# Scheduling and buffer-placement pass over the fused layer: input gain row, first-tile statistics, V evacuation, forget-gate pacing, Strassen operand preparation and the start of the down projection

A Trainium2 kernel in Tile, reviewed for correctness before it was run.

## The reference

~~~python
import jax, jax.numpy as jnp
from jax import lax
import numpy as np
D_MODEL = 1024
BATCH = 1
SEQ = 512
DEPTH = 1
CONV_CH = D_MODEL // 2
CONV_WIDTH = 31
N_HEADS = 8
HEAD_DIM = 64
ATTN_WIDTH = N_HEADS * HEAD_DIM
D_FF = ((8 * D_MODEL // 3 + 255) // 256) * 256
Q_BLOCK = 128
EPS = 1e-6
COL_SIZES = (2 * CONV_CH,
             ATTN_WIDTH,
             ATTN_WIDTH,
             ATTN_WIDTH,
             N_HEADS,
             D_MODEL,
             D_MODEL)
IN_COLS = sum(COL_SIZES)
COL_SPLITS = tuple(int(s) for s in np.cumsum(COL_SIZES)[:-1])
kernel_name = "hybrid_conformer_conv_fox_attention_swiglu"
def rmsnorm(x, g):
    xf = x.astype(jnp.float32)
    inv = lax.rsqrt(jnp.mean(xf * xf, axis=-1, keepdims=True) + EPS)
    return (xf * inv).astype(x.dtype) * g
def layernorm(x, g, b):
    xf = x.astype(jnp.float32)
    mu = jnp.mean(xf, axis=-1, keepdims=True)
    var = jnp.mean(jnp.square(xf - mu), axis=-1, keepdims=True)
    return ((xf - mu) * lax.rsqrt(var + EPS)).astype(x.dtype) * g + b
def causal_depthwise_conv(a, w, b):
    out = lax.conv_general_dilated(
        a, w[:, None, :], window_strides=(1,), padding=[(CONV_WIDTH - 1, 0)],
        dimension_numbers=("NWC", "WIO", "NWC"), feature_group_count=CONV_CH)
    return out + b
def conformer_conv_branch(a_in, w_dw, b_dw, g_ln, b_ln, w_out):
    a = a_in[..., :CONV_CH] * jax.nn.sigmoid(a_in[..., CONV_CH:])
    a = causal_depthwise_conv(a, w_dw, b_dw)
    a = jax.nn.silu(layernorm(a, g_ln, b_ln))
    return a @ w_out
def forgetting_attention(q, k, v, f_logit, b_forget, g_q, g_k):
    B, S, _ = q.shape
    nb = S // Q_BLOCK
    def heads(t, g):
        t = t.reshape(B, S, N_HEADS, HEAD_DIM)
        if g is not None:
            t = rmsnorm(t, g)
        return t.transpose(0, 2, 1, 3)
    qh, kh, vh = heads(q, g_q), heads(k, g_k), heads(v, None)
    log_f = jax.nn.log_sigmoid(f_logit.astype(jnp.float32) + b_forget.astype(jnp.float32))
    c = jnp.cumsum(log_f, axis=1).transpose(0, 2, 1)
    scale = HEAD_DIM ** -0.5
    q_blocks = qh.reshape(B, N_HEADS, nb, Q_BLOCK, HEAD_DIM).transpose(2, 0, 1, 3, 4)
    c_blocks = c.reshape(B, N_HEADS, nb, Q_BLOCK).transpose(2, 0, 1, 3)
    k_pos = jnp.arange(S)
    def one_block(args):
        qi, ci, i = args
        s = jnp.einsum("bhqd,bhkd->bhqk", qi, kh).astype(jnp.float32) * scale
        s = s + ci[..., :, None] - c[:, :, None, :]
        q_pos = i * Q_BLOCK + jnp.arange(Q_BLOCK)
        s = jnp.where(k_pos[None, :] <= q_pos[:, None], s, -jnp.inf)
        p = jax.nn.softmax(s, axis=-1).astype(vh.dtype)
        return jnp.einsum("bhqk,bhkd->bhqd", p, vh)
    out = lax.map(one_block, (q_blocks, c_blocks, jnp.arange(nb)))
    return out.transpose(1, 0, 3, 2, 4).reshape(B, S, ATTN_WIDTH)
def setup_inputs(seed: int = 0) -> dict:
    key = jax.random.key(seed)
    ks = jax.random.split(key, 20)
    f32 = jnp.float32
    def nrm(k, shape, fan_in):
        return jax.random.normal(k, shape, f32) * fan_in ** -0.5
    def gain(k, shape):
        return 1.0 + 0.02 * jax.random.normal(k, shape, f32)
    return {
        "x": jax.random.normal(ks[0], (BATCH, SEQ, D_MODEL), f32),
        "g_mix": gain(ks[1], (DEPTH, D_MODEL)),
        "w_in": nrm(ks[2], (DEPTH, D_MODEL, IN_COLS), D_MODEL),
        "b_forget": jax.random.uniform(ks[3], (DEPTH, N_HEADS), f32, 2.0, 5.0),
        "w_dw": nrm(ks[4], (DEPTH, CONV_WIDTH, CONV_CH), CONV_WIDTH),
        "b_dw": 0.02 * jax.random.normal(ks[5], (DEPTH, CONV_CH), f32),
        "g_conv_ln": gain(ks[6], (DEPTH, CONV_CH)),
        "b_conv_ln": 0.02 * jax.random.normal(ks[7], (DEPTH, CONV_CH), f32),
        "w_conv_out": nrm(ks[8], (DEPTH, CONV_CH, D_MODEL), CONV_CH),
        "g_q": gain(ks[9], (DEPTH, HEAD_DIM)),
        "g_k": gain(ks[10], (DEPTH, HEAD_DIM)),
        "w_attn_out": nrm(ks[11], (DEPTH, ATTN_WIDTH, D_MODEL), ATTN_WIDTH),
        "w_out": nrm(ks[12], (DEPTH, D_MODEL, D_MODEL), D_MODEL),
        "g_ffn": gain(ks[13], (DEPTH, D_MODEL)),
        "w_ffn_in": nrm(ks[14], (DEPTH, D_MODEL, 2 * D_FF), D_MODEL),
        "w_ffn_out": nrm(ks[15], (DEPTH, D_FF, D_MODEL), D_FF),
    }
def reference(x, g_mix, w_in, b_forget, w_dw, b_dw, g_conv_ln, b_conv_ln, w_conv_out,
              g_q, g_k, w_attn_out, w_out, g_ffn, w_ffn_in, w_ffn_out):
    for l in range(DEPTH):
        h = rmsnorm(x, g_mix[l])
        proj = h @ w_in[l]
        a_in, q, k, v, f_logit, gate_a, gate_b = jnp.split(proj, COL_SPLITS, axis=-1)
        y_conv = conformer_conv_branch(a_in, w_dw[l], b_dw[l], g_conv_ln[l],
                                       b_conv_ln[l], w_conv_out[l])
        y_attn = forgetting_attention(q, k, v, f_logit, b_forget[l], g_q[l], g_k[l]) @ w_attn_out[l]
        merged = jax.nn.sigmoid(gate_a) * y_conv + jax.nn.sigmoid(gate_b) * y_attn
        x = x + merged @ w_out[l]
        h2 = rmsnorm(x, g_ffn[l])
        gu = h2 @ w_ffn_in[l]
        x = x + (jax.nn.silu(gu[..., :D_FF]) * gu[..., D_FF:]) @ w_ffn_out[l]
    return x
_drawn_inputs = setup_inputs
def setup_inputs(seed=0):
    import zlib
    import numpy as np
    out = dict(_drawn_inputs(seed))
    spreads = {}
    factors = {'g_mix': 5.522,
     'b_dw': 10.492,
     'g_conv_ln': 20.209,
     'b_conv_ln': 48.698,
     'g_q': 8.0,
     'g_k': 8.0,
     'g_ffn': 10.351}
    for name, (base, spread) in spreads.items():
        noise = np.random.default_rng([zlib.crc32(name.encode()), seed]).standard_normal(out[name].shape)
        drawn = base * np.exp(spread * noise) if base else spread * noise
        out[name] = __import__('jax').numpy.asarray(drawn.astype(out[name].dtype))
    for name, factor in factors.items():
        out[name] = (out[name] * factor).astype(out[name].dtype)
    return out
~~~

## The kernel before

This version passed the check below.

Parts that the change does not touch are left out, as marked.

~~~python
from contextlib import ExitStack, contextmanager
import concourse.bass as bass
import concourse.tile as tile
from concourse import mybir
from concourse._compat import with_exitstack
from concourse.masks import make_causal_mask, make_identity, make_upper_triangular
F32 = mybir.dt.float32
F32R = mybir.dt.float32r
BF16 = mybir.dt.bfloat16
AF = mybir.ActivationFunctionType
ALU = mybir.AluOpType
AX = mybir.AxisListType
P = 128
S = 512
NT = S // P
D = 1024
KT = D // P
CC = 512
NJ = CC // P
CW = 31
H = 8
HD = 64
AW = H * HD
DFF = 2816
NF = DFF // P
EPS = 1e-6
NEG = -1e30
A1, A2, Q0, K0, V0, GA0, GB0 = 0, 512, 1024, 1536, 2048, 2568, 3592
@with_exitstack
def hybrid_layer(ctx, tc, x, g_mix, w_in, b_forget, w_dw, b_dw, g_ln, b_ln, w_conv_out,
                 g_q, g_k, w_attn_out, w_out, g_ffn, w_ffn_in, w_ffn_out, out):
    nc = tc.nc
    A, G = nc.scalar, nc.gpsimd
# ... lines 34 to 36 left out
    keep = ctx.enter_context(tc.tile_pool(name="keep", bufs=1))
    wp = ctx.enter_context(tc.tile_pool(name="wp", bufs=2))
    big = ctx.enter_context(tc.tile_pool(name="big", bufs=1))
    sm = ctx.enter_context(tc.tile_pool(name="sm", bufs=4))
    ps = ctx.enter_context(tc.tile_pool(name="ps", bufs=4, space=bass.MemoryType.PSUM))
    side = tc.alloc_tile_pool(name="side", bufs=1, side="right", reuse_waits="tile")
    ctx.enter_context(tc.manual_schedule())
    def acc(n=512):
        return ps.tile([P, n], F32, tag="acc", name="acc")
    def mx(n=512):
        return ps.tile([P, n], F32, tag="mx", name="mx")
    def slot(dt=F32, name="s2"):
        return big.tile([P, 542], dt, tag="s2", bufs=26, name=name)
    def g8(dt=F32, name="g8"):
        return side.tile([P, 4, 512], dt, tag="g8", bufs=5, name=name)
    def x4(dt=F32, name="x4"):
        return big.tile([P, D], dt, tag="x4", bufs=4, name=name)
    def wk(dt=F32, name="wk"):
        return big.tile([P, 512], dt, tag="wk", bufs=4, name=name)
    def split(hi, lo, src):
        A.copy(hi, src)
        V.tensor_tensor(lo, src, hi.bitcast(F32), op=ALU.subtract)
# ... lines 59 to 98 left out
    class Clocked:
        def __init__(self, engine, adds):
            self.engine, self.adds = engine, adds
        def __getattr__(self, name):
            f = getattr(self.engine, name)
            def call(out, *args, **kw):
                n = 1
                for d in out.shape[1:]:
# ... lines 107 to 109 left out
            return call
    def v_adds(name, n, args):
        if name in ("tensor_reduce", "bn_stats"):
            n = 512
        Line.ve_adds((66 + n * (8 if name == "reciprocal" else 1)) / 0.96 + 20)
    def t_adds(name, n, args):
        if name == "transpose":
            Line.pe_adds(56 if args[0].dtype == F32R else 107)
        else:
            Line.pe_adds(max(n / 2.4, 107) if args[0].dtype == F32R else n / 0.6)
    V, T = Clocked(nc.vector, v_adds), Clocked(nc.tensor, t_adds)
# ... lines 121 to 136 left out
    RAW = 3
    by_dma = [*range(gq[0], gg[0][0]), *range(gg[1][0], gg[-1][-1] + 1)]
    loaded, ready = [], []
    def halves(d):
        return [(0, d["c0"])] + ([(d["n"], d["pair"])] if d["pair"] is not None else [])
    def w_rows(d, c0):
        rows = d["w"][d["k0"] * P:(d["k0"] + d["nk"]) * P, :].rearrange("(k p) c -> p k c", p=P)
        return rows[:, :, c0:c0 + d["n"]]
    def load(i):
        while len(loaded) <= min(i, len(plan) - 1):
            d = plan[len(loaded)]
            n = d["n"]
            cols = n * (1 if d["pair"] is None else 2)
            raw = wp.tile([P, d["nk"], cols], F32, tag="raw", bufs=RAW, name="wraw")
            for at, c0 in halves(d):
                nc.sync.dma_start(raw[:, :, at:at + n], w_rows(d, c0))
            loaded.append(raw)
    def prepare(i):
        while len(ready) <= min(i, len(plan) - 1):
            load(len(ready))
            raw = loaded[len(ready)]
            loaded[len(ready)] = None
            hi = wp.tile(list(raw.shape), F32R, tag="whi", bufs=3, name="whi")
            lo = wp.tile(list(raw.shape), F32R, tag="wlo", bufs=3, name="wlo")
            A.copy(hi, raw)
            if len(ready) in by_dma:
                d = plan[len(ready)]
                A.activation(lo, raw, AF.Copy, scale=-1.0)
                for at, c0 in halves(d):
                    G.dma_start(lo[:, :, at:at + d["n"]], w_rows(d, c0), accum_op=ALU.add)
            else:
                V.tensor_tensor(lo, raw, hi.bitcast(F32), op=ALU.subtract)
            ready.append((hi, lo))
    def chunk(i):
# ... lines 171 to 174 left out
    def mm3(o, l_hi, l_lo, r_hi, r_lo, first, last):
        T.matmul(o, l_hi, r_hi, start=first, stop=False)
        T.matmul(o, l_hi, r_lo, start=False, stop=False)
        T.matmul(o, l_lo, r_hi, start=False, stop=last)
    def t_block(o, ch, col, r_of, k_end, passes=(0, 1, 2), by_k=True):
        hi, lo, k0, nk = ch
        if by_k and passes == (0, 1, 2):
            order = [(kk, p) for kk in range(nk) for p in passes]
        else:
            order = [(kk, p) for p in passes for kk in range(nk)]
        for kk, p in order:
# ... lines 186 to 199 left out
    def n_group(group, l_of, done, tail=1, accs=acc):
# ... lines 201 to 216 left out
        chs = [ready[i] + (plan[i]["k0"], plan[i]["nk"]) for i in last]
        todo = [(t, ch) for t in range(NT) for ch in chs]
        for t, ch in todo:
            one(ch, t)
            if t == NT - 1 and (tail == 1 or ch is not chs[-1]):
                prepare(last[0] + 3 + [c is ch for c in chs].index(True))
            if ch is chs[-1]:
                done(t, bank[t])
            Line.tick()
    def gain_row(g, queue):
        rows = [slot(name="grow")[0:1, :512] for _ in range(2)]
        for c, r_ in enumerate(rows):
            queue.dma_start(r_, g[:, c * 512:(c + 1) * 512])
        return rows
    def gain_bcast(row, bank):
        res = []
        for c in range(2):
            b_ = bank()
            T.matmul(b_, onesr.bitcast(F32)[0:1, :], row[c], start=True, stop=True)
            res.append(b_)
        return res
    xt = [x4(name=f"x{t}") for t in range(NT)]
    def load_x(t, queues):
        for c, queue in zip((0, 512), queues):
            queue.dma_start(xt[t][:, c:c + 512], x[t * P:(t + 1) * P, c:c + 512])
    load_x(0, (nc.sync, A))
    load_x(1, (nc.sync, A))
    row = gain_row(g_mix, nc.sync)
    onesr = keep.tile([P, P], F32R, name="onesr")
    V.memset(onesr.bitcast(F32), 1.0)
    ident = keep.tile([P, P], F32, name="ident")
    make_identity(nc, ident)
    nhalf = keep.tile([P, 32], F32, name="nhalf")
    V.memset(nhalf, -0.5)
    load(1)
    load_x(2, (nc.sync, nc.sync))
    load_x(3, (nc.sync, nc.sync))
    load(2)
    g_ps = gain_bcast(row, acc)
    hT_hi = side.tile([P, KT, S], F32R, name="hT_hi")
    hT_lo = side.tile([P, KT, S], F32R, name="hT_lo")
    def rstd(ss, scale, n=1):
        ms = sm.tile([P, n], F32, tag=f"ms{n}", bufs=4 if n == 1 else 2, name="ms")
        V.tensor_scalar(ms, ss, scale, EPS, op0=ALU.mult, op1=ALU.add)
        return power(ms, n)
    def power(ms, n=1):
        r = sm.tile([P, n], F32, tag=f"rs{n}", bufs=4 if n == 1 else 2, name="rs")
# ... lines 264 to 267 left out
    def mean_sq(dst, tl, c):
        junk = wk(BF16, name="junk")
        A.activation(junk, half(tl, c), AF.Square, scale=D ** -0.5, accum_out=dst[:, c:c + 1])
    def rstd2(ms2):
        ms = sm.tile([P, 1], F32, tag="ms1", name="ms")
        V.scalar_tensor_tensor(ms, ms2[:, 0:1], EPS, ms2[:, 1:2], op0=ALU.add, op1=ALU.add)
        return power(ms)
    def x_stats(t, on_both=False):
        ms2 = sm.tile([P, 2], F32, tag="ms2", name="ms2")
        mean_sq(ms2, xt[t], 0)
        if on_both:
            xh = half(xt[t], 1)
            V.tensor_tensor_reduce(wk(name="junk_v"), xh, xh, 1.0 / D, 0.0, op0=ALU.mult, op1=ALU.add,
                                   accum_out=ms2[:, 1:2])
        else:
            mean_sq(ms2, xt[t], 1)
        return rstd2(ms2)
    def transpose4(src):
        pt = mx()
        for k in range(4):
            T.transpose(pt[:, k * P:(k + 1) * P], src[:, k * P:(k + 1) * P], ident)
        return pt
    def to_hT(t, c, pt, hi, lo):
        split(hi[:, c * 4:c * 4 + 4, t * P:(t + 1) * P], lo[:, c * 4:c * 4 + 4, t * P:(t + 1) * P],
              pt.rearrange("p (k c) -> p k c", c=P))
    def x_scale(t, c, inv):
        V.scalar_tensor_tensor(half(xt[t], c), half(xt[t], c), inv, g_ps[c], op0=ALU.mult, op1=ALU.mult)
    def x_rest(t):
        for c in range(2):
            x_scale(t, c, inv[t])
        yield 3
        for c in range(2):
            to_hT(t, c, transpose4(half(xt[t], c)), hT_hi, hT_lo)
    apad = [None] * NJ
    def conv_in(j, p1, p2, c0=0, n=S):
        sg = wk(name="sg")
        A.activation(sg[:, :n], p2, AF.Sigmoid)
        V.tensor_tensor(apad[j][:, 30 + c0:30 + c0 + n], p1, sg[:, :n], op=ALU.mult)
    for j in range(NJ):
        apad[j] = slot(name=f"apad{j}")
        G.memset(apad[j][:, :30], 0.0)
    def first_pairs(groups, r_hi, r_lo, late, done, early=None):
        (a0, a1), (b0, b1) = groups
        def ahead(i):
# ... lines 312 to 315 left out
        for i, hf in ((a0, 0), (a1, 0), (b0, 0), (a0, 1), (a1, 1), (b0, 1), (b1, 0), (b1, 1)):
            if i in (a0, b0):
                banks[i, hf] = [(mx if (i, hf) == (b0, 1) else acc)(256) for _ in range(2)]
            bank = banks[i - plan[i]["k0"] // 4, hf]
            cs = slice(hf * 256, hf * 256 + 256)
# ... lines 321 to 326 left out
            if (i, hf) == (a0, 0):
                passes = (1, 2)
                for s in range(2):
                    t_block(bank[s], ch, s * P, r_of, KT - 1, (0,))
                if early:
                    early()
            if (i, hf) == (a1, 0):
                ahead(b0)
            for s in range(2):
                t_block(bank[s], ch, s * P, r_of, KT - 1, passes, by_k=hf == 1)
                if s and hf and i < b1:
                    ahead(b1 + (a0, a1, b0).index(i))
                if s and i in (a1, b1):
                    done(i == b1, bank, hf * 256, 256)
                Line.tick()
    inv = [x_stats(0, True), None, None, None]
    x_scale(0, 0, inv[0])
    pt0 = [transpose4(half(xt[0], 0))]
    inv[1] = x_stats(1, True)
    x_scale(1, 0, inv[1])
    x_scale(0, 1, inv[0])
    pt0.append(transpose4(half(xt[0], 1)))
    x_scale(1, 1, inv[1])
    to_hT(0, 0, pt0[0], hT_hi, hT_lo)
    pt1 = transpose4(half(xt[1], 0))
    prepare(0)
    to_hT(1, 0, pt1, hT_hi, hT_lo)
    to_hT(0, 1, pt0[1], hT_hi, hT_lo)
    def x_second():
        pt = transpose4(half(xt[1], 1))
        prepare(1)
        ms2 = sm.tile([P, 2], F32, tag="ms2", name="ms2")
        mean_sq(ms2, xt[2], 0)
        to_hT(1, 1, pt, hT_hi, hT_lo)
        mean_sq(ms2, xt[2], 1)
        inv[2] = rstd2(ms2)
        inv[3] = x_stats(3)
    x_th = [Line.spawn(x_rest(t), t - 2) for t in (2, 3)]
    first_pairs(ga1[:2], hT_hi, hT_lo, lambda: Line.join(*x_th),
                lambda j, bank, c0, n: conv_in(j, bank[0], bank[1], c0, n), x_second)
    identr = side.tile([P, P], F32R, name="identr")
    A.copy(identr, ident)
    prm_n = big.tile([34, CC], F32, tag="wk", bufs=4, name="prm_n")
    G.dma_start(prm_n[:CW, :], w_dw[0])
# ... lines 371 to 373 left out
    gqk = side.tile([P, 2, HD], F32, name="gqk")
    G.dma_start(gqk[:, 0, :], g_q.broadcast_to([P, HD]))
    G.dma_start(gqk[:, 1, :], g_k.broadcast_to([P, HD]))
    bf = side.tile([P, H], F32, name="bf")
    G.dma_start(bf, b_forget.broadcast_to([P, H]))
    tri = big.tile([P, P], F32, tag="wk", bufs=4, name="tri")
    make_upper_triangular(nc, tri, 1.0, diag=True)
    mask = side.tile([P, S], F32, name="mask")
    G.memset(mask, 0.0)
    make_causal_mask(nc, mask[:, 384:512], NEG)
    trir = side.tile([P, P], F32R, name="trir")
    prm = side.tile([P, NJ, 34], F32, name="prm")
# ... lines 386 to 390 left out
    V.tensor_copy(prm.rearrange("p j c -> p (j c)"), pp[:, :NJ * 34])
    A.copy(trir, tri)
    V.tensor_tensor(gqk[:, 0, :], gqk[:, 0, :], gqk[:, 1, :], op=ALU.mult)
    V.tensor_scalar(gqk[:, 0, :], gqk[:, 0, :], HD ** -0.5, None, op0=ALU.mult)
    cv = [slot(name=f"cv{j}") for j in range(NJ)]
    def conv():
        for js in ((0, 1), (2, 3)):
            for tap in range(CW):
                for j in js:
                    yield False
                    if tap == 0:
                        V.tensor_scalar(cv[j][:, :S], apad[j][:, 0:S], prm[:, j, 0:1], prm[:, j, CW:CW + 1],
                                        op0=ALU.mult, op1=ALU.add)
                    else:
                        V.scalar_tensor_tensor(cv[j][:, :S], apad[j][:, tap:tap + S], prm[:, j, tap:tap + 1],
                                               cv[j][:, :S], op0=ALU.mult, op1=ALU.add)
    Line.filler = conv()
    def conv_done(s, bank):
# ... lines 409 to 411 left out
    def qk_done(dst):
        def done(t, b):
            A.copy(dst[:, t, :], b)
        return done
    def qk_norm(dst, gain):
        ssh = sm.tile([P, NT * H], F32, tag="ssh", bufs=2, name="ssh")
        for t in range(NT):
            sq = wk(name="sq")
            A.activation(sq, dst[:, t, :], AF.Square)
            yield 1
            V.tensor_reduce(ssh[:, t * H:(t + 1) * H], sq.rearrange("p (h d) -> p h d", d=HD), axis=AX.X, op=ALU.add)
        inv = rstd(ssh, 1.0 / HD, NT * H)
        yield 8
        for t in range(NT):
            d3 = dst[:, t, :].rearrange("p (h d) -> p h d", d=HD)
            V.tensor_tensor(d3, d3, inv[:, t * H:(t + 1) * H].unsqueeze(2).to_broadcast([P, H, HD]), op=ALU.mult)
            if gain is not None:
                yield 1
                G.tensor_tensor(d3, d3, gain.unsqueeze(1).to_broadcast([P, H, HD]), op=ALU.mult)
            yield 1
    qn, kn = g8(name="qn"), g8(name="kn")
    n_group(gq, h_l, qk_done(qn))
    qn_th = Line.spawn(qk_norm(qn, gqk[:, 0, :]))
    n_group(gk, h_l, qk_done(kn))
    kn_th = Line.spawn(qk_norm(kn, None))
    vv = [[slot(F32R, "vv") for _ in range(2)] for _ in range(NT)]
    v4 = lambda t, g: vv[t][g][:, :512].rearrange("p (q b s d) -> p q b s d", b=2, s=2, d=HD)
    fz = side.tile([P, NT, H], F32, name="fz")
    def v_done(g):
        def done(t, b):
            raw = wk(name="v")
            n = 256 + H * g
            A.copy(raw[:, :n], b[:, :n])
            if g == 1:
                V.tensor_tensor(fz[:, t, :], raw[:, 256:256 + H], bf, op=ALU.add)
            src = raw[:, :256].rearrange("p (q b d) -> p q b d", b=2, d=HD)
            for odd in range(2):
                A.copy(v4(t, g)[:, :, odd, odd, :], src[:, :, odd, :])
            for odd in range(2):
                G.tensor_tensor(v4(t, g)[:, :, odd, 1 - odd, :], src[:, :, odd, :],
                                v4(t, g)[:, :, odd, odd, :].bitcast(F32), op=ALU.subtract)
        return done
    c_q = side.tile([P, NT, H, 2], F32R, name="c_q")
    c_k = side.tile([P, NT, H, 2], F32R, name="c_k")
    def forget():
        scr, scr_r = wk(name="scr"), wk(F32R, name="scr_r")
        part = lambda tl, i: tl[:, i * NT * H:(i + 1) * NT * H].rearrange("p (t h) -> p t h", h=H)
        az, e, t1, t2, sr, lf, pre, c_n = (part(scr, i) for i in range(8))
        V.tensor_scalar(az, fz, -1.0, None, op0=ALU.mult)
        V.tensor_tensor(az, az, fz, op=ALU.max)
        A.activation(e, az, AF.Exp, scale=-1.0)
        yield 2
        V.tensor_scalar(az, fz, 0.0, None, op0=ALU.min)
        V.tensor_scalar(t1, e, 2.0, None, op0=ALU.add)
        V.reciprocal(t1, t1)
        V.tensor_tensor(t1, t1, e, op=ALU.mult)
        V.tensor_tensor(t2, t1, t1, op=ALU.mult)
        V.tensor_scalar(sr, t2, 1.0 / 15, None, op0=ALU.mult)
        for n in (13, 11, 9, 7, 5, 3):
            V.scalar_tensor_tensor(sr, sr, 1.0 / n, t2, op0=ALU.add, op1=ALU.mult)
        V.scalar_tensor_tensor(sr, sr, 1.0, t1, op0=ALU.add, op1=ALU.mult)
        V.scalar_tensor_tensor(lf, sr, -2.0, az, op0=ALU.mult, op1=ALU.add)
        V.memset(pre[:, 0, :], 0.0)
        for t in range(1, NT):
            V.tensor_tensor(pre[:, t, :], pre[:, t - 1, :], lf[:, t - 1, :], op=ALU.add)
        lf_hi, lf_lo, pr_hi, pr_lo = (part(scr_r, i) for i in range(4))
        split(lf_hi, lf_lo, lf)
        split(pr_hi, pr_lo, pre)
        yield 7
        co = mx()[:, :NT * H]
        fl2 = lambda a_: a_.rearrange("p t h -> p (t h)")
        T.matmul(co, trir, fl2(lf_hi), start=True, stop=False)
        T.matmul(co, trir, fl2(lf_lo), start=False, stop=False)
        T.matmul(co, onesr, fl2(pr_hi), start=False, stop=False)
        T.matmul(co, onesr, fl2(pr_lo), start=False, stop=True)
        V.tensor_copy(c_n, co.rearrange("p (t h) -> p t h", h=H))
        split(c_q[:, :, :, 0], c_q[:, :, :, 1], c_n)
        V.tensor_scalar(c_k, c_q.bitcast(F32), -1.0, None, op0=ALU.mult)
    n_group(gv[0], h_l, v_done(1))
    fg_th = Line.spawn(forget())
    n_group(gv[1], h_l, v_done(0))
    sq_t, sk_t = [], []
    for i in range(2):
        a_ = side.tile([P, NT, 196], F32R, name=f"sq{i}")
        b_ = side.tile([P, NT, 132], F32R, name=f"sk{i}")
        G.memset(a_.bitcast(F32)[:, :, 194:196], 1.0)
        G.memset(b_.bitcast(F32)[:, :, 128:130], 1.0)
        sq_t.append(a_)
        sk_t.append(b_)
    OT = [None] * 4
    def h_split(h):
        hs = slice(h * HD, (h + 1) * HD)
        sq, sk = sq_t[h % 2], sk_t[h % 2]
        A.copy(sk[:, :, 64:128], kn[:, :, hs])
        A.copy(sq[:, :, 0:64], qn[:, :, hs])
        A.copy(sq[:, :, 64:128], sq[:, :, 0:64].bitcast(F32))
        G.tensor_tensor(sk[:, :, 0:64], kn[:, :, hs], sk[:, :, 64:128].bitcast(F32), op=ALU.subtract)
        G.tensor_tensor(sq[:, :, 128:192], qn[:, :, hs], sq[:, :, 0:64].bitcast(F32), op=ALU.subtract)
    def h_aug(h):
        G.tensor_copy(sq_t[h % 2][:, :, 192:194], c_q[:, :, h, :].bitcast(F32))
        G.tensor_copy(sk_t[h % 2][:, :, 130:132], c_k[:, :, h, :].bitcast(F32))
    def h_tr(src, c0, n, copy):
        pt = mx()
        for t in range(NT):
            T.transpose(pt[:n, t * P:(t + 1) * P].bitcast(F32R), src[:, t, c0:c0 + n], identr)
        o = slot(F32R, "qkt")
        copy(o[:n, :S], pt[:n, :])
        return o
    where = {0: (0, 0), 1: (1, 0), 2: (2, 0), 3: (2, 256)}
    def h_scores(ops):
# ... lines 522 to 525 left out
        for i in (3, 2, 0, 1):
            n = (i + 1) * P
            o = 384 if i == 0 else 0
            qs = slice(i * P, n)
            sp[i] = banks[i][:, o:o + n]
            T.matmul(sp[i], q1[:, qs], k1[:, :n], start=True, stop=False)
            T.matmul(sp[i], q2[:68, qs], k2[:68, :n], start=False, stop=True)
        probs = {}
        nms = {}
        rs_ = {}
        for i in (3, 2, 1, 0):
            n = (i + 1) * P
            pr = wk(name="p")
            nm = sm.tile([P, 1], F32, tag="nm", name="nm")
            V.tensor_tensor_reduce(pr[:, :n], sp[i], mask[:, 512 - n:], -1.0, 3.0e38,
                                   op0=ALU.add, op1=ALU.min, accum_out=nm)
            rsum = sm.tile([P, 1], F32, tag="rsum", name="rsum")
            A.activation(pr[:, :n], pr[:, :n], AF.Exp, bias=nm, scale=-1.0, accum_out=rsum)
            probs[i] = pr
            rs_[i] = rsum
        for i in (3, 2, 1, 0):
            n = (i + 1) * P
            rinv = sm.tile([P, 1], F32, tag="rinv", name="rinv")
# ... lines 549 to 564 left out
    def h_out(h, banks):
        pv = mx()
        todo = [(kb, 0) for kb in range(NT)] + [(kb, 1) for kb in reversed(range(NT))]
        for kb, w in todo:
            b_, o = where[kb]
            part_ = banks[b_][w]
            n = S - kb * P
            first, last = (kb, w) == todo[0], (kb, w) == todo[-1]
            lv = vv[kb][h // 4][:, (h % 4) * P:(h % 4 + 1) * P]
            T.matmul(pv[:, kb * P:], lv, part_[:, o:o + n], start=first, stop=last)
        if h % 2 == 0:
            OT[h // 2] = big.tile([P, 2, S], F32R, tag="x4", bufs=4, name="OT")
        rs = slice((h % 2) * HD, (h % 2 + 1) * HD)
        rl = slice((1 - h % 2) * HD, (2 - h % 2) * HD)
        o_ = wk(name="o")
        A.copy(o_[rs, :], pv[rl, :])
        V.tensor_tensor(o_[rs, :], pv[rs, :], o_[rs, :], op=ALU.add)
        A.copy(OT[h // 2][rs, 0, :], o_[rs, :])
# ... lines 583 to 627 left out
    def conv_norm():
# ... lines 629 to 634 left out
        for t in range(NT):
# ... lines 636 to 638 left out
            st = sm.tile([P, 6], F32, tag="bst", name="bst")
            V.bn_stats(st, pt)
            mv = sm.tile([P, 2], F32, tag="mv", name="mv")
# ... lines 642 to 648 left out
        for j in range(NJ):
# ... lines 650 to 656 left out
            yield 1
    while Line.filler and not next(Line.filler, True):
        pass
    Line.filler = None
# ... lines 661 to 666 left out
    def m_split(g, s, hi, lo):
        A.copy(hi[:, :S], gate[0, g][:, s, :])
        yield 1 + g
        V.tensor_tensor(lo[:, :S], gate[0, g][:, s, :], hi[:, :S].bitcast(F32), op=ALU.subtract)
    def yc_done(g):
        def done(s, bank):
            V.tensor_tensor(gate[0, g][:, s, :], bank[s], gate[0, g][:, s, :], op=ALU.mult)
            (V if g else G).tensor_tensor(gate[0, g][:, s, :], gate[0, g][:, s, :], gate[1, g][:, s, :], op=ALU.add)
            hi, lo = slot(F32R, "mhi"), slot(F32R, "mlo")
            merged.append((hi, lo))
# ... lines 677 to 682 left out
    for g in range(2):
        t_group(gya[g], cols4, ot_r, ya_done(g), before=lambda i: Line.join(att_th) if i == gya[0][1] else None)
    Line.join(sig_th, ln_th)
    row = gain_row(g_ffn, G)
    Line.spawn(gate_sigmoid(0))
    for g in range(2):
# ... lines 689 to 695 left out
    ms2 = [sm.tile([P, 2], F32, tag="ms2", name="ms2") for _ in range(NT)]
    norm_th = [None] * NT
    def o_done(c):
        def done(t, b):
            V.tensor_tensor(half(x1[t], c), half(x1[t], c), b, op=ALU.add)
            mean_sq(ms2[t], x1[t], c)
            if c == 0 and t == 2:
                Line.spawn(gain2(), 4)
            if c == 1:
                norm_th[t] = Line.spawn(norm2(t), 1, order=-t)
        return done
    def gain2():
        for b_ in gain_bcast(row, mx):
            g_bc2.append(slot(name="gffn")[:, :S])
            A.copy(g_bc2[-1], b_)
        yield 0
    m_l = lambda k, t: (merged[k][0][:, t * P:(t + 1) * P], merged[k][1][:, t * P:(t + 1) * P])
    Line.join(*m_ths)
    side.release()
    side = tc.alloc_tile_pool(name="ffn", bufs=1, side="right", reuse_waits="tile")
    KH = KT // 2
    NP = NF // 2
    def f4(dt=F32, name="f4"):
        return side.tile([P, KH, 256], dt, tag="f4", bufs=22, name=name)
    op_n = [0]
    def wp4(dt=F32R, name="wo"):
        tag = ("raw", "whi", "wlo")[op_n[0] % 3]
        op_n[0] += 1
        return wp.tile([P, KH, 256], dt, tag=tag, bufs=3, name=name)
    def raw4(dt=F32R, name="wo"):
        return wp.tile([P, KH, 256], dt, tag="raw", bufs=3, name=name)
    def w_quarter(m, u, c):
        c0 = u * DFF + m * 256
        return w_ffn_in[c * 512:(c + 1) * 512, c0:c0 + 256].rearrange("(k p) c -> p k c", p=P)
    WHERE = {"A11": (0, 0), "A12": (0, 1), "A21": (1, 0), "A22": (1, 1)}
    wq = {}
    def f_load(m, key):
        if m >= NP:
            return
        wq[m, key] = t = f4(name="w" + key)
        nc.sync.dma_start(t, w_quarter(m, *WHERE[key]))
    def f_sum(m, key):
        if key == "S1":
            wq[m, key] = f4(name="wS1")
            V.tensor_tensor(wq[m, key], wq[m, "A21"], wq[m, "A22"], op=ALU.add)
            return
        a, b, o = {"S2": ("S1", "A11", "A11"), "S3": ("A11", "A21", "A21"), "S4": ("A12", "A11", "A12")}[key]
        V.tensor_tensor(wq[m, o], wq[m, a], wq[m, b], op=ALU.subtract)
    SRC = {1: "A11", 2: "A12", 3: "A12", 4: "A22", 5: "S1", 6: "A11", 7: "A21"}
    ops_ = {}
    def w_neg(m, p, alloc=wp4):
        lo = alloc(F32R, "wl")
        ops_[m, p] = [None, lo]
        A.activation(lo, wq[m, SRC[p]], AF.Copy, scale=-1.0)
        G.dma_start(lo, w_quarter(m, *WHERE[SRC[p]]), accum_op=ALU.add)
    def w_hi(m, p, alloc=wp4):
        hi = alloc(F32R, "wh")
        A.copy(hi, wq[m, SRC[p]])
        ops_.setdefault((m, p), [None, None])[0] = hi
    def w_lo(m, p, alloc=wp4):
# ... lines 756 to 760 left out
    for m in range(2, NP):
        if m + 1 < NP:
            seq += [(m, 5), (m, 6), (m + 1, 1), (m, 7), (m + 1, 2), (m, 4), (m, 3)]
        else:
            seq += [(m, 6), (m, 5), (m, 7), (m, 3), (m, 4)]
    at = {s_: n for n, s_ in enumerate(seq)}
    NS = len(seq)
    todo = [[] for _ in range(NS)]
    def plan_for(m, p, lead, fn, *args):
        if (m, p) in at:
            todo[max(at[m, p] - lead, 0)].append((fn, args))
    B11, B21, B22, T1, T2, T3, T4 = range(7)
    B_OF = {1: B11, 2: B21, 3: B22, 4: T4, 5: T1, 6: T2, 7: T3}
    bop = {}
    def b_op(q):
        if q not in bop:
            bop[q] = f4(F32R, "bh"), f4(F32R, "bl")
        return bop[q]
# ... lines 779 to 783 left out
    def norm2(t):
        inv = rstd2(ms2[t])
        yield 1
        hh = [wk(name="h2"), wk(name="h2")]
        th, pos = divmod(t, 2)
        cs = slice(pos * P, pos * P + P)
        def scale(c):
            V.scalar_tensor_tensor(hh[c], half(x1[t], c), inv, g_bc2[c], op0=ALU.mult, op1=ALU.mult)
        def turn(c):
            pt = transpose4(hh[c])
            h_raw[t, c] = k4(slot(name="hr"))
            A.copy(h_raw[t, c], k4(pt))
        def b_hi(q, src):
            A.copy(b_op(q)[0][:, :, cs], src)
        def b_lo(q, src):
            hi, lo = b_op(q)
            V.tensor_tensor(lo[:, :, cs], src, hi[:, :, cs].bitcast(F32), op=ALU.subtract)
        def sub(o, a, b):
            V.tensor_tensor(o, a, b, op=ALU.subtract)
# ... lines 803 to 837 left out
    X, Y, Z = {}, {}, {}
    def product(m, p):
# ... lines 840 to 846 left out
        elif p == 5:
            Y[m] = mx()
        o = Z[m] if p == 2 else Y[m] if p in (3, 5) else X[m]
        for f in range(2):
            fs = slice(f * P, f * P + P)
            for w in range(3):
                for k in range(KH):
                    first = new and f + w + k == 0
                    T.matmul(o[:, f * 256:f * 256 + 256], (hi, hi, lo)[w][:, k, fs], (bh, bl, bh)[w][:, k, :],
                             start=first, stop=w == 2 and k == KH - 1, skip_group_check=not (new and f == 0))
    c11, c12, c22 = {}, {}, {}
    def combine(m, p):
        if p == 1:
            c11[m] = wk(name="c11")
            A.copy(c11[m], X[m])
        elif p == 2:
            V.tensor_tensor(c11[m], Z[m], c11[m], op=ALU.add)
            A.activation(c11[m], c11[m], AF.Silu)
        elif p == 5:
            c22[m] = slot(name="c22")[:, :S]
            A.copy(c22[m], Y[m])
        elif p == 6:
            c12[m] = wk(name="c12")
            A.copy(c12[m], X[m])
        elif p == 7:
            V.tensor_tensor(c22[m], X[m], c22[m], op=ALU.add)
        elif p == 4:
            for i in range(2):
# ... lines 875 to 877 left out
                V.tensor_tensor(act[2 * m + i][:, :256], c11[m][:, hs], X[m][:, hs], op=ALU.mult)
        elif p == 3:
            V.tensor_tensor(c12[m], Y[m], c12[m], op=ALU.add)
            A.activation(c12[m], c12[m], AF.Silu)
            for i in range(2):
                if act[2 * m + i] is None:
                    act[2 * m + i] = slot(name="act")[:, :S]
                hs = slice(i * 256, i * 256 + 256)
                V.tensor_tensor(act[2 * m + i][:, 256:], c12[m][:, hs], c22[m][:, hs], op=ALU.mult)
    def prep_first():
        yield 0
        for m, p in ((0, 1), (0, 2), (1, 1), (1, 2)):
            w_hi(m, p, f4)
            w_lo(m, p, f4)
            yield 2
        for m in range(2):
            for key in ("S1", "S3", "S2", "S4"):
                f_sum(m, key)
                yield 1
    def prep_5():
        yield 0
        w_hi(0, 5, raw4)
        w_lo(0, 5, raw4)
    def one(n):
        product(*seq[n])
        combine(*seq[n])
    down, acts = {}, {}
    def d_rows(k):
        return w_ffn_out[k * P:(k + 1) * P, :]
    def down_load(k):
        if k < NF:
            raw = wp.tile([P, D], F32, tag="raw", bufs=3, name="wd")
            nc.sync.dma_start(raw, d_rows(k))
            down[k] = raw
    def down_split(k):
        if k < NF:
            raw = down[k]
            hi = wp.tile([P, D], F32R, tag="whi", bufs=3, name="wdh")
            lo = wp.tile([P, D], F32R, tag="wlo", bufs=3, name="wdl")
            split(hi, lo, raw)
            down[k] = hi, lo
    def act_split(k):
        if k < NF:
            hi, lo = f4(F32R, "ah"), f4(F32R, "al")
            hi, lo = (t.rearrange("p k c -> p (k c)")[:, :S] for t in (hi, lo))
            split(hi, lo, act[k])
            acts[k] = hi, lo
    for m in range(NP):
        if m > 1:
            plan_for(m, 2, 5, w_neg, m, 2)
            plan_for(m, 2, 2, w_hi, m, 2)
            plan_for(m, 1, 2, w_hi, m, 1)
            plan_for(m, 1, 2, w_lo, m, 1)
        plan_for(m, 4, 5, w_neg, m, 4)
        plan_for(m, 4, 2, w_hi, m, 4)
        if m > 1:
            plan_for(m, 5, 4, f_sum, m, "S1")
            plan_for(m, 5, 4, f_sum, m, "S3")
            plan_for(m, 5, 3, f_sum, m, "S2")
            plan_for(m, 5, 3, f_sum, m, "S4")
        for p in (5, 6, 7, 3):
            if (m, p) != (0, 5):
                lead = 3 if at[m, p] < 8 else 2
                plan_for(m, p, lead, w_hi, m, p)
                plan_for(m, p, lead, w_lo, m, p)
    loads = {4: [(2, "A11")], 5: [(2, "A12")], 7: [(2, "A21")], 8: [(2, "A22")], 11: [(3, "A12")], 12: [(3, "A11")]}
    for m in range(2, NP - 1):
        loads[at[m, 6] - 2] = [(m + 1, "A21"), (m + 1, "A22")]
        loads[at[m, 7] - 2] = [(m + 2, "A12")]
        loads[at[m, 4] - 2] = [(m + 2, "A11")]
    first_th = Line.spawn(prep_first(), 3)
    n_group(go[0], m_l, o_done(0), accs=mx)
    fifth_th = Line.spawn(prep_5(), 6)
    n_group(go[1], m_l, o_done(1), tail=3)
    Line.join(first_th, fifth_th, norm_th[0], norm_th[1])
    n2, n3 = (lambda: Line.step(norm_th[2])), (lambda: Line.step(norm_th[3]))
    tokens = {1: (n3, n2, n2), 2: (n3, n3, n2), 3: (n3, n2), 4: (n3, n2), 5: (n3,), 6: (n2, n3)}
    for n in range(NS):
        for th in tokens.get(n, ()):
            th()
        for fn, args in todo[n]:
            fn(*args)
        for m, key in loads.get(n, ()):
            f_load(m, key)
        one(n)
        if n >= NS - 4:
            i = n - NS + 4
            if i < 3:
                down_load(i)
            if i > 0:
                down_split(i - 1)
            if i > 1:
                act_split(i - 2)
    banks = [(acc, acc, mx, mx)[i % 4]() for i in range(8)]
    for k in range(NF):
        down_load(k + 3)
        if k > 0:
            down_split(k + 2)
        act_split(k + 2)
        hi, lo = down[k]
        for i in range(8):
            t, c = divmod(i, 2)
            ts, cs = slice(t * P, (t + 1) * P), slice(c * 512, (c + 1) * 512)
            mm3(banks[i], acts[k][0][:, ts], acts[k][1][:, ts], hi[:, cs], lo[:, cs], k == 0, k == NF - 1)
            if k == NF - 1:
                V.tensor_tensor(x1[t][:, cs], x1[t][:, cs], banks[i], op=ALU.add)
                nc.sync.dma_start(out[t * P:(t + 1) * P, cs], x1[t][:, cs])
    side.release()
_INS = ["x", "g_mix", "w_in", "b_forget", "w_dw", "b_dw", "g_conv_ln", "b_conv_ln", "w_conv_out",
        "g_q", "g_k", "w_attn_out", "w_out", "g_ffn", "w_ffn_in", "w_ffn_out"]
_OUTS = [((1, 512, 1024), "float32")]
def kernel(**inputs):
# ... lines 990 to 992 left out
    nc = _bacc.Bacc("TRN2", target_bir_lowering=False, num_devices=1)
    arrays, args = {}, []
    for name in _INS:
        a = _np.ascontiguousarray(inputs[name])
        arrays[f"in_{name}_dram"] = a
        args.append(nc.dram_tensor(f"in_{name}_dram", a.shape, mybir.dt.from_np(a.dtype), kind="ExternalInput").ap())
    for i, (shape, dtype) in enumerate(_OUTS):
        dt = mybir.dt.from_np(_np.dtype(dtype))
        args.append(nc.dram_tensor(f"out_{i}_dram", shape, dt, kind="ExternalOutput").ap())
    with tile.TileContext(nc) as tc:
        hybrid_layer(tc, *args)
    r = _run(nc, [arrays], core_ids=[0])
    return r.results[0]["out_0_dram"]
~~~

## The change

The change removes stalls without touching the arithmetic. The `g_mix` row goes first on the sync queue as one DMA, and row-tile 1 takes its statistics on the scalar engine alone. V is split straight from PSUM, without a staging copy. Operands of the early feed-forward products are prepared up to five products ahead in `whi`/`wlo`, while `raw` still holds the pair for product (0,5). The first down-projection loads and splits start one product earlier.

~~~diff
--- before.py
+++ after.py
@@ -238,11 +238,13 @@
     xt = [x4(name=f"x{t}") for t in range(NT)]
     def load_x(t, queues):
         for c, queue in zip((0, 512), queues):
             queue.dma_start(xt[t][:, c:c + 512], x[t * P:(t + 1) * P, c:c + 512])
+    g_row = g8(name="grow")
+    nc.sync.dma_start(g_row[0:1, 0:2, :], g_mix.rearrange("o (c n) -> o c n", c=2))
+    row = [g_row[0:1, c, :] for c in range(2)]
     load_x(0, (nc.sync, A))
     load_x(1, (nc.sync, A))
-    row = gain_row(g_mix, nc.sync)
     onesr = keep.tile([P, P], F32R, name="onesr")
     V.memset(onesr.bitcast(F32), 1.0)
     ident = keep.tile([P, P], F32, name="ident")
     make_identity(nc, ident)
@@ -341,11 +343,11 @@
                 Line.tick()
     inv = [x_stats(0, True), None, None, None]
     x_scale(0, 0, inv[0])
     pt0 = [transpose4(half(xt[0], 0))]
-    inv[1] = x_stats(1, True)
+    inv[1] = x_stats(1)
+    x_scale(0, 1, inv[0])
     x_scale(1, 0, inv[1])
-    x_scale(0, 1, inv[0])
     pt0.append(transpose4(half(xt[0], 1)))
     x_scale(1, 1, inv[1])
     to_hT(0, 0, pt0[0], hT_hi, hT_lo)
     pt1 = transpose4(half(xt[1], 0))
@@ -438,18 +440,15 @@
     v4 = lambda t, g: vv[t][g][:, :512].rearrange("p (q b s d) -> p q b s d", b=2, s=2, d=HD)
     fz = side.tile([P, NT, H], F32, name="fz")
     def v_done(g):
         def done(t, b):
-            raw = wk(name="v")
-            n = 256 + H * g
-            A.copy(raw[:, :n], b[:, :n])
             if g == 1:
-                V.tensor_tensor(fz[:, t, :], raw[:, 256:256 + H], bf, op=ALU.add)
-            src = raw[:, :256].rearrange("p (q b d) -> p q b d", b=2, d=HD)
+                V.tensor_tensor(fz[:, t, :], b[:, 256:256 + H], bf, op=ALU.add)
+            src = b[:, :256].rearrange("p (q b d) -> p q b d", b=2, d=HD)
             for odd in range(2):
                 A.copy(v4(t, g)[:, :, odd, odd, :], src[:, :, odd, :])
             for odd in range(2):
-                G.tensor_tensor(v4(t, g)[:, :, odd, 1 - odd, :], src[:, :, odd, :],
+                V.tensor_tensor(v4(t, g)[:, :, odd, 1 - odd, :], src[:, :, odd, :],
                                 v4(t, g)[:, :, odd, odd, :].bitcast(F32), op=ALU.subtract)
         return done
     c_q = side.tile([P, NT, H, 2], F32R, name="c_q")
     c_k = side.tile([P, NT, H, 2], F32R, name="c_k")
@@ -474,11 +473,12 @@
         V.memset(pre[:, 0, :], 0.0)
         for t in range(1, NT):
             V.tensor_tensor(pre[:, t, :], pre[:, t - 1, :], lf[:, t - 1, :], op=ALU.add)
         lf_hi, lf_lo, pr_hi, pr_lo = (part(scr_r, i) for i in range(4))
+        yield 3
         split(lf_hi, lf_lo, lf)
         split(pr_hi, pr_lo, pre)
-        yield 7
+        yield 4
         co = mx()[:, :NT * H]
         fl2 = lambda a_: a_.rearrange("p t h -> p (t h)")
         T.matmul(co, trir, fl2(lf_hi), start=True, stop=False)
         T.matmul(co, trir, fl2(lf_lo), start=False, stop=False)
@@ -718,9 +718,9 @@
     def f4(dt=F32, name="f4"):
         return side.tile([P, KH, 256], dt, tag="f4", bufs=22, name=name)
     op_n = [0]
     def wp4(dt=F32R, name="wo"):
-        tag = ("raw", "whi", "wlo")[op_n[0] % 3]
+        tag = ("whi", "wlo")[op_n[0] % 2] if op_n[0] < 6 else ("raw", "whi", "wlo")[op_n[0] % 3]
         op_n[0] += 1
         return wp.tile([P, KH, 256], dt, tag=tag, bufs=3, name=name)
     def raw4(dt=F32R, name="wo"):
         return wp.tile([P, KH, 256], dt, tag="raw", bufs=3, name=name)
@@ -892,9 +892,9 @@
             yield 2
         for m in range(2):
             for key in ("S1", "S3", "S2", "S4"):
                 f_sum(m, key)
-                yield 1
+                yield 1 + m
     def prep_5():
         yield 0
         w_hi(0, 5, raw4)
         w_lo(0, 5, raw4)
@@ -936,9 +936,9 @@
             plan_for(m, 5, 3, f_sum, m, "S2")
             plan_for(m, 5, 3, f_sum, m, "S4")
         for p in (5, 6, 7, 3):
             if (m, p) != (0, 5):
-                lead = 3 if at[m, p] < 8 else 2
+                lead = 5 if at[m, p] < 8 else 2
                 plan_for(m, p, lead, w_hi, m, p)
                 plan_for(m, p, lead, w_lo, m, p)
     loads = {4: [(2, "A11")], 5: [(2, "A12")], 7: [(2, "A21")], 8: [(2, "A22")], 11: [(3, "A12")], 12: [(3, "A11")]}
     for m in range(2, NP - 1):
@@ -952,22 +952,27 @@
     Line.join(first_th, fifth_th, norm_th[0], norm_th[1])
     n2, n3 = (lambda: Line.step(norm_th[2])), (lambda: Line.step(norm_th[3]))
     tokens = {1: (n3, n2, n2), 2: (n3, n3, n2), 3: (n3, n2), 4: (n3, n2), 5: (n3,), 6: (n2, n3)}
     for n in range(NS):
+        early = n < 3
+        if early:
+            for fn, args in todo[n]:
+                fn(*args)
         for th in tokens.get(n, ()):
             th()
-        for fn, args in todo[n]:
-            fn(*args)
+        if not early:
+            for fn, args in todo[n]:
+                fn(*args)
         for m, key in loads.get(n, ()):
             f_load(m, key)
         one(n)
-        if n >= NS - 4:
-            i = n - NS + 4
+        if n >= NS - 5:
+            i = n - NS + 5
             if i < 3:
                 down_load(i)
-            if i > 0:
+            if 0 < i < 4:
                 down_split(i - 1)
-            if i > 1:
+            if 1 < i < 4:
                 act_split(i - 2)
     banks = [(acc, acc, mx, mx)[i % 4]() for i in range(8)]
     for k in range(NF):
         down_load(k + 3)
~~~

## The check

The check is the build for the chip, then a run in the instruction-level simulator with its race detector on. The run must end, and the outputs must be finite and agree with the reference within bounds. The ways it can end:

A. it passes
B. a data race: two accesses to the same memory (SBUF, PSUM or DRAM) that nothing orders, a PSUM bank conflict among them
C. a semaphore race: a wait that different increments can meet, or an increment or clear that is not ordered with a wait and can change what the wait sees
D. deadlock or hang: instructions wait on each other for ever, whether the build finds the cycle, the simulator stops, or the run times out
E. NaN or inf turns up in an output or on the way
F. wrong values: finite, but they differ from the reference by more than the check allows
G. a read of memory that was never written or still holds another tile's data, or an access out of bounds
H. the build refuses the kernel: no space, an operand or instruction that the hardware rules do not allow, or a check of the builder such as low-precision accumulation
I. the chip stops the program with an error

## The review, before the run

The riskiest part is slot lifetime in `wp` (tags `raw`, `whi`, `wlo`, three slots each), so it comes first.

**Tail of the feed-forward loop.** This place deserves the least trust.
- 72 operand pairs go through `wp4`, so ops are numbered 0 to 143, and the tags for `op_n >= 6` are unchanged.
- The last `whi` tiles are 136 (negated residual of (10,4), alive to NS-1), 139 (hi of (10,7), alive to NS-3) and 142 (lo of (10,3), alive to NS-2).
- `down_split(0)` is now emitted after product NS-4, when all three are alive. Its `A.copy` must wait for product NS-3, emitted later. `down_split(1)` likewise waits for NS-2, and `down_split(2)` for NS-1.
- Before the change each split came after the product that freed its slot.

A deadlock needs one of those products to depend on scalar or vector work queued behind the waiting copy.
- (10,7) needs operands made at NS-5 and `A.copy(c12[m], X[m])` from NS-5. Both are earlier.
- (10,3) needs operands from `todo[NS-4]` and the `c22` copy of (10,5). Both precede `down_split(0)`.
- (10,4) needs its hi copy from `todo[NS-3]` and the `c22` add of (10,7). Both precede `down_split(1)`.
- In `wlo`, `down_split(2)` waits for tile 143, which product NS-1 frees. That closes no cycle either.
- `raw`: `down_load(0)` takes a slot freed by NS-6 or NS-5, tile 141 the next, and `down_load(1)` the slot freed by NS-4. `down_load(2)` waits only for `down_split(0)`.

So no engine-level cycle exists. The remaining doubt is whether `manual_schedule` demands a free slot in written order. The old code probably already broke such a rule. If (0,5) runs as product 4, its two `raw4` tiles were alive while old ops 0 and 3 also asked for `raw`.

**Start of the loop.** The initial `seq` is hidden.
- If products 5, 6 and 7 are ordinary pairs, lead 5 emits them at n = 0, 1, 2. Their six tiles fill exactly three `whi` and three `wlo` slots.
- Op 6 takes the third `raw` slot beside the (0,5) pair. Op 7 asks for `whi` about n = 6, after product 5 has released one.
- With (0,4) among the first eight products the counts still stay at three or fewer.
- Running `todo` before the norm steps for n < 3 is safe. The sums it reads are complete after `Line.join(first_th, fifth_th, ...)`, and earlier reads only free `f4` slots sooner.

**`prep_first`.** `yield 1 + m` leaves m = 0 and the allocation of `S1` for m = 1 at their old ticks. Only in-place sums move, so the tight 22-slot `f4` count is unchanged.

**V evacuation.**
- `b` holds at least `256 + H * g` written columns, as the old copy read them.
- Each vector instruction has one PSUM input, and the old GpSimd subtract is correctly moved to `V`.
- Views match at [P, 2, 64].
- Scalar and vector engines now both read one bank. The Trainium skill's PSUM page says read against read also collides, so ordering matters. Tile serialises same-bank pairs of two engines within a tensor.
- The accumulator is released after ops emitted inside `done`, before the next group reuses it.

**Forget gate.** The split `yield 3` / `yield 4` keeps the total of 7. `scr_r` is first written later, and `v_done` no longer takes `wk`, so pressure on four slots falls.

**Gain row.** The DMA writes [1, 2, 512], and the matmuls read only `g_row[0:1, c, :]`. The `g8` slot is free after two matmuls. The gate tiles still wait only on `qn` or `kn`, as before.

**Statistics.** `x_stats(1)` fills both columns of `ms2` through `mean_sq`. The reordered `x_scale` calls are independent. `mx` still holds three transposes out of four banks.

**Conv filler.** Extra vector time shifts convolution taps later. Convolution tiles, `vv` and one attention working set appear to fit 26 `s2` slots together.

**Numerics.** Every expression is unchanged apart from the engine that computes it.

A 77%, B 4%, C 1%, D 11%, E 1%, F 2%, G 2%, H 2%, I 0%

Forecast: A

## The result

The version passed the check. It also gave the right result on a Trainium2 chip.

## An earlier try

An earlier version of this change deadlocked:

~~~text
DeadlockException: Deadlock detected!
Tile wl_3722 (needed by I-3723, InstTensorTensor from kernel.py::109) is waiting for a slot of tag 'raw' of pool 'wp' (bufs=3); all of that tag's slots are held by wh_3545, wh_3689, wl_3547.
If the tiles on a line above must be live at the same time, raise bufs= for their tag or give some of them another tag.
  line 1007, in kernel: with tile.TileContext(nc) as tc:
~~~

From that version to this one:

~~~diff
--- before.py
+++ after.py
@@ -713,19 +713,19 @@
     Line.join(*m_ths)
     side.release()
     side = tc.alloc_tile_pool(name="ffn", bufs=1, side="right", reuse_waits="tile")
     KH = KT // 2
     NP = NF // 2
     def f4(dt=F32, name="f4"):
         return side.tile([P, KH, 256], dt, tag="f4", bufs=22, name=name)
     op_n = [0]
     def wp4(dt=F32R, name="wo"):
-        tag = ("raw", "whi", "wlo")[op_n[0] % 3]
+        tag = ("whi", "wlo")[op_n[0] % 2] if op_n[0] < 6 else ("raw", "whi", "wlo")[op_n[0] % 3]
         op_n[0] += 1
         return wp.tile([P, KH, 256], dt, tag=tag, bufs=3, name=name)
     def raw4(dt=F32R, name="wo"):
         return wp.tile([P, KH, 256], dt, tag="raw", bufs=3, name=name)
     def w_quarter(m, u, c):
         c0 = u * DFF + m * 256
         return w_ffn_in[c * 512:(c + 1) * 512, c0:c0 + 256].rearrange("(k p) c -> p k c", p=P)
     WHERE = {"A11": (0, 0), "A12": (0, 1), "A21": (1, 0), "A22": (1, 1)}
     wq = {}
~~~

## Which parts matter

Each of these was run through the same check:

- the change without its part at lines 242 to 244 (from `load_x(0, (nc.sync, A))`) of the kernel before: passed the check
- the change without its part at lines 345 to 447 (from `inv[1] = x_stats(1, True)`) of the kernel before: passed the check
- the change without its part at lines 451 to 480 (from `G.tensor_tensor(v4(t, g)[:, :, odd, 1 - odd, :], src[:, :, odd, :],`) of the kernel before: was refused by the build ("ValueError: I-1118 (InstTensorTensor): ins[0], tensor 'acc_1024', is in PSUM, which the Pool engine (nc.gpsimd) cannot read or write, and the compiler refuses it. Issue this instruction on nc.vector or nc.scalar, or give it a tensor in SBUF /   line 1007, in kernel: hybrid_layer(tc, *args) /   line 489, in hybrid_layer: n_group(gv[0], h_l, v_done(1))")

## Why

The riskiest place is the `raw` tag at the start of the feed-forward loop, and the earlier try decides it. That try differed from this version only in the `wp4` tag line. It had the longer lead and the early `todo` order, but still `("raw", "whi", "wlo")[op_n[0] % 3]`.

In code order, the three holders come first.
- `prep_5` makes a pair through `raw4`, both tiles in `raw`. `wh_3545` and `wl_3547` fit only that pair, because two consecutive `wp4` calls never share a tag.
- `wh_3689` fits `wp4` op 0, which the old rule sent to `raw`.

The waiter comes later. `wl_3722` fits op 3, the next op sent to `raw`. The numbers agree with op 0 in trip 0 and op 3 in trip 1:
- 3689 to 3692 are two tiles and their two writes;
- 27 numbers follow: 2 × 3 × 4 = 24 matmuls, one bank tile, and the `c11` tile with its copy;
- 3720 and 3721 are the next hi tile and its write, and 3722 is the lo tile.

The bank tile and the first entry of `seq` stand in omitted lines, so this is a fit and not a proof.

The products that release the holders stand after the waiter. So I-3723, a subtract, waits for a `raw` slot that only later products free. For n < 3 the norm steps in `tokens` now follow `todo`, so their vector work is queued behind that subtract. Product (0,5) uses `T1`. If those steps feed `T1`, which omitted lines would show, the cycle is closed: subtract, slot, product (0,5), `T1`, vector queue, subtract. That last link is inferred.

The passing version sends ops 0 to 5 to `("whi", "wlo")[op_n[0] % 2]`, three tiles to each tag, which is exactly three slots each. Op 6 is then the first to ask for `raw`, beside the (0,5) pair, and takes the third slot. So none of ops 0 to 6 has to wait for product (0,5).

The V evacuation holds because two edits go together. Without the staging copy `src` is a view of the PSUM tile `b`, and the low-part subtract is now `V.tensor_tensor`. The run without the later part left that subtract on `G`, and the build refused it: `'acc_1024', is in PSUM, which the Pool engine (nc.gpsimd) cannot read or write`. The run that kept the vector subtract but restored the copy passed, so only one of the mixtures is illegal. Values do not move: an fp32 copy of `b` and `b` itself give the same high and low parts. The subtract reads the high part that `A.copy` wrote, and Tile orders the two engines on the bank.

At the tail, `down_split(0)` is emitted after product NS-4 and its `whi` tile waits for product NS-3, emitted later. That closes no cycle. Product (10,7) needs operands from `todo[NS-5]` and the `c12` copy of trip NS-5, both ahead of the waiting copy on their queues. Putting work that (10,7) needs behind that copy would close one (not run).

The gain row and the tile-1 statistics are not needed for correctness: runs without each of those parts passed. The gain row writes `g_row[0:1, 0:2, :]` and the matmuls read only those rows.

The evidence does not separate the longer lead from the early `todo` order as causes of the earlier deadlock. `yield 1 + m`, the split of the forget-gate yield and the earlier down projection were not run alone.

## On a chip

The version also gave the right result on a Trainium2 chip, so little is left open on values. The Trainium skill's PSUM page says two engines on one bank and quadrant at once raise an error and can return wrong data, reads against reads included, which the scalar and vector reads of `b` in `v_done` would risk if they were not ordered. How many chip runs were made and what the rescheduling gains in time are not shown.

## The review in hindsight

The forecast was right. Two steps carried it. For the start of the loop it counted: "Their six tiles fill exactly three `whi` and three `wlo` slots", with op 6 taking the third `raw` slot. The earlier try shows that this allocation is what separates a pass from a deadlock. For V it found the GpSimd subtract "correctly moved to `V`", and the refused run shows that the move was needed.

Two points fell short. It said of the tail "This place deserves the least trust", yet the shown deadlock lay at the start, one tag line away.

It also wrote "Running `todo` before the norm steps for n < 3 is safe" after checking only the sums and the `f4` slots. It did not ask what happens if a subtract in that early `todo` has to wait for a slot, with the norm steps' vector work queued behind it. The step is safe because the new tag line leaves the six early tiles no need to wait for product (0,5). The review had that count in hand and did not join it to the reorder.

Its tail count of ops 136, 139, 142 and 143 agrees with the code and with the pass.

## What to carry to other kernels

When operand preparation is moved earlier, recount each tag's live tiles at the new place, including tiles that another allocator puts under the same tag: in the earlier try the `raw4` pair and, by the fit of the ids, op 0 filled three `raw` slots, and op 3 had to wait. Then look at what is queued on the waiting engine behind the write that would wait. When a staging copy out of PSUM is removed, check the engine of every later reader, because GpSimd cannot read PSUM and the build refuses it.
